# A change to a kernel

A Trainium2 kernel in raw Bass. Each change is traced through the code before it is run; then its result is given, and at the end why.

## The inputs

From the reference program:

~~~python
D_MODEL = 1024
BATCH = 1
SEQ = 1024
DEPTH = 2
DEC_BATCH = 8
DEC_SEQ = 8
PAST_LEN = 8192
PAGE_SIZE = 128
MLA_HEADS = 8
QK_NOPE = 64
QK_ROPE = 32
V_HEAD = 64
Q_LORA = 384
KV_LORA = 256
D_MLA = MLA_HEADS * V_HEAD
ROPE_THETA = 10000.0
ATTN_SCALE = (QK_NOPE + QK_ROPE) ** -0.5
Q_BLOCK = 128
D_CONV = 256
CONV_W = 3
R_HEADS = 4
R_HEAD = 64
D_R = R_HEADS * R_HEAD
W_LORA = 64
A_LORA = 64
SHIFT_W = 3 * D_R + W_LORA + A_LORA
GN_EPS = 64e-5
RMS_EPS = 1e-6
N_BRANCH = 3
SPLITS = (Q_LORA, KV_LORA, QK_ROPE, D_MLA,
          D_CONV, D_CONV, D_CONV, D_CONV,
          SHIFT_W, D_R,
          N_BRANCH * D_MODEL)
PROJ_W = Q_LORA + KV_LORA + QK_ROPE + D_MLA + 4 * D_CONV + SHIFT_W + D_R + N_BRANCH * D_MODEL
kernel_name = 'hybrid_mla_shortconv_rwkv7_step'
~~~

The reference program's inputs, by name, type and shape:

~~~text
x_prompt: float32 [1, 1024, 1024]
x_sample: float32 [8, 8, 1024]
cache_mla_ckv: float32 [2, 640, 128, 256]
cache_mla_kpe: float32 [2, 640, 128, 32]
state_conv: float32 [2, 8, 2, 256]
state_rwkv_shift: float32 [2, 8, 896]
state_rwkv: float32 [2, 8, 4, 64, 64]
page_table: int32 [8, 64]
c_prompt: float32 [1, 1024]
c_sample: float32 [8, 1024]
norm_g: float32 [2, 1024]
w_ada: float32 [2, 1024, 3072]
b_ada: float32 [2, 3072]
w_in: float32 [2, 1024, 6432]
q_norm_g: float32 [2, 384]
w_q_b: float32 [2, 384, 768]
kv_norm_g: float32 [2, 256]
w_uk: float32 [2, 256, 8, 64]
w_uv: float32 [2, 256, 8, 64]
w_mla_out: float32 [2, 512, 1024]
conv_w: float32 [2, 3, 256]
w_conv_out: float32 [2, 256, 1024]
rwkv_mu: float32 [2, 896]
rwkv_w0: float32 [2, 256]
rwkv_w2: float32 [2, 64, 256]
rwkv_a0: float32 [2, 256]
rwkv_a2: float32 [2, 64, 256]
rwkv_k_k: float32 [2, 256]
rwkv_k_a: float32 [2, 256]
rwkv_r_k: float32 [2, 4, 64]
rwkv_gn_g: float32 [2, 256]
rwkv_gn_b: float32 [2, 256]
w_rwkv_out: float32 [2, 256, 1024]
w_out: float32 [2, 1024, 1024]
final_norm_g: float32 [1024]
~~~

## The kernel

This version passes the check below. Parts that the changes do not touch are left out, as marked.

~~~python
from contextlib import ExitStack
import numpy as np
import concourse.bass as bass
from concourse import mybir
F32 = mybir.dt.float32
I32 = mybir.dt.int32
ALU = mybir.AluOpType
ACT = mybir.ActivationFunctionType
AX = mybir.AxisListType
P = 128
D_MODEL, SEQ, DEPTH = 1024, 1024, 2
BATCHES, STEPS = 8, 8
# ... lines 13 to 25 left out
KD = D_MODEL // P
# ... lines 27 to 44 left out
PROJ_W = COL_GM + 3 * D_MODEL
# ... lines 46 to 57 left out
def constants():
# ... lines 59 to 96 left out
    half = ROPE // 2
# ... lines 98 to 106 left out
    where, col = {}, 0
    for name, a in parts.items():
        where[name] = (col, a.shape[1])
        col += a.shape[1]
    return where, np.concatenate([a.astype(np.float32) for a in parts.values()], axis=1)
class Steps:
    def __init__(self, sem, names):
        self.sem, self.at, self.last = sem, {n: i + 1 for i, n in enumerate(names)}, 0
        assert len(self.at) == len(names)
# ... lines 116 to 127 left out
class Phase(ExitStack):
    made, retired, KEPT = 0, [], 3
    def __init__(self, nc, name):
        super().__init__()
        Phase.made += 1
        self.nc, self.name, self.sems, self.held = nc, f"{name}{Phase.made}", [], ExitStack()
    def sb(self, name, shape, dtype=F32, side="left"):
        return self.enter_context(self.nc.sbuf_tensor(f"{self.name}_{name}", shape, dtype, side=side))
    def bank(self, name, shape=(P, 512)):
        return self.enter_context(self.nc.psum_tensor(f"{self.name}_{name}", list(shape), F32))
# ... lines 138 to 149 left out
def keep_pace(pe, s, bank, n, width=256):
    for _ in range(n):
        pe.matmul(bank[:, 0:width], s.tab["ones"], s.tables[:, 0:width], start=True, stop=True)
def setup_shared(nc, ctx, ins, outs, table_where, tables):
# ... lines 154 to 163 left out
    s.ccol = sb("ccol", [P, KD, 32])
# ... lines 165 to 167 left out
    s.cq, s.ckv = s.latents[:, 0:3, :], s.latents[:, 3:5, :]
# ... lines 169 to 182 left out
    return s.vecs[:, a:a + w].unsqueeze(2).to_broadcast([P, w, n])
def by_batch(ap, cols):
    return ap[:, cols, 1:1 + BATCHES].unsqueeze(2).to_broadcast([P, BATCHES, STEPS])
def residual(s, k):
    return s.o_mla[:, k, :] if k < 4 else s.o_conv[:, k - 4, :] if k < 6 else s.o_rw[:, k - 6, :]
def residual_parts(s):
    return ((s.o_mla, 0, 4), (s.o_conv, 4, 2), (s.o_rw, 6, 2))
class Modulation:
# ... lines 191 to 199 stand in the diff
    def load(self, queue, t):
        if t < len(self.jobs):
            l, n = self.jobs[t]
            if t >= len(self.bufs):
                queue.wait_ge(self.tile_done, 4 * (t - len(self.bufs) + 1))
            src = self.s.ins["w_ada"][l].rearrange("(k p) n -> p k n", p=P)[:, :, n * self.WC:(n + 1) * self.WC]
# ... lines 206 to 229 stand in the diff
        bank = self.mod_bank if bank is None else bank
        l, n = self.jobs[t]
# ... lines 232 to 238 stand in the diff
        bank = self.mod_bank if bank is None else bank
        b = l * N_VECS + VECS["b_ada"][0]
        return dve.tensor_tensor(self.s.mod[l][:, j0:j1, :],
                                 bank[:, self.column(l, j0):self.column(l, j1)].rearrange("p (j b) -> p j b", b=1 + BATCHES),
                                 self.s.vecs[:, b + j0:b + j1].unsqueeze(2).to_broadcast([P, j1 - j0, 1 + BATCHES]), ALU.add)
    def gain(self, dve, l, done, count):
        gain, g = self.s.gain[l], l * N_VECS + VECS["norm_g"][0]
# ... lines 246 to 248 left out
def start(nc, s):
    xp = s.ins["x_prompt"][0]
    xs = s.ins["x_sample"].rearrange("b t d -> (b t) d")
    N_TILES, FIRST, N_ADA = SEQ // P + 1, 2 * P + 16 + P + DEPTH, 2 * Modulation.TILES // 3
    tokens = lambda i: (i * P, P) if i < SEQ // P else (SEQ, SAMPLE)
    shapes = {"rwkv_r_k": "h i -> (h i)", "conv_w": "j c -> (j c)"}
    with Phase(nc, "start") as ph:
        xrow = ph.sb("xrow", [P, N_TILES, D_MODEL])
        sq = ph.sb("sq", [P, D_MODEL])
# ... lines 258 to 262 left out
        craw = ph.sb("craw", [1 + BATCHES, D_MODEL])
        csil = ph.sb("csil", [1 + BATCHES, D_MODEL])
        page_ids = ph.sb("page_ids", [GROUP, N_PAGE_GROUPS], I32)
        page_ids_f = ph.sb("page_ids_f", [GROUP, N_PAGE_GROUPS])
        bufs = [ph.sb(f"ada{i}", [P, KD, Modulation.WC])[:] for i in range(3)]
        bufs += [a[:].rearrange("p k t -> p (k t)")[:, 0:KD * Modulation.WC].rearrange("p (k n) -> p k n", k=KD) for a in (s.cq, s.ckv)]
        ada = Modulation(ph, s, [(0, n + part) for n in range(N_ADA // 2) for part in (0, N_ADA // 2)], bufs, ph.sb("rows", [P, 2, Modulation.WC]))
        small, rb = ph.bank("small"), [ph.bank(f"rb{i}") for i in range(2)]
        xb = [[ph.bank(f"x{i}") for i in range(2)], rb]
        mod_banks = [ada.mod_bank, xb[0][0]]
# ... lines 273 to 281 left out
        with nc.Block() as block:
            @block.sync
            def _(sp):
# ... lines 285 to 293 left out
                for t in range(N_ADA):
                    ada.load(sp, t)
# ... lines 296 to 311 left out
            def _(pe):
# ... lines 313 to 337 left out
                def turn(t):
                    if t >= 4 and t % 2 == 0:
                        pe.wait_ge(modulated, 2 * t - 6)
                    ada.turn(pe, t, mod_banks[t // 2 % 2])
                dve_s.wait(pe, "c")
                ada.multiply(pe, 0)
                spread_roots()
                ada.multiply(pe, 1)
                turn(0)
# ... lines 347 to 349 left out
                turn(1)
                ada.multiply(pe, 2)
# ... lines 352 to 354 left out
                for t in range(3, N_ADA):
                    ada.multiply(pe, t)
                    turn(t - 1)
                turn(N_ADA - 1)
# ... lines 359 to 363 left out
            def _(act):
# ... lines 365 to 367 left out
                for i in range(N_TILES):
# ... lines 369 to 375 left out
                    act.activation(s.o_side[:, :, t0:t0 + n], turned_view[:, :, 0:n], ACT.Copy).then_inc(copied[1], 1)
                act.wait_ge(squared, N_TILES)
                act.activation(ms[:], ms[:], ACT.Sqrt, scale=1.0 / D_MODEL, bias=eps[:, 0:1]).then_inc(rooted, 1)
# ... lines 379 to 382 left out
                ada.copy_act(act, 0)
                for (bank, b0, n), tiles in zip(segments, (4, 8, 9)):
                    act.wait_ge(spread, tiles)
                    act.activation(rstd[:, b0:b0 + n], bank[:, 0:n], ACT.Copy).then_inc(kept, 1)
                ada.copy_act(act, 1)
                ada.copy_act(act, 2)
                for q in range(N_ADA // 2 - 1):
                    modulate_prompt(2 * q)
                    modulate_prompt(2 * q + 1)
                    ada.copy_act(act, 2 * q + 3)
                    if 2 * q + 4 < N_ADA:
                        ada.copy_act(act, 2 * q + 4)
                modulate_prompt(KD - 2)
            @block.vector
            def _(dve):
                dve.memset(eps[:], 1e-6)
                dve.memset(s.ccol[:], 0.0)
                dve.memset(ms[:], 0.0).then_inc(cleared, 1)
                for i in range(N_TILES):
# ... lines 402 to 404 left out
                    if i == 4:
                        pe_s.wait(dve, "c")
                        dve.wait_ge(cleared, 1)
                        dve_s.done(dve.tensor_copy(s.ccol[:, :, 0:1 + BATCHES],
# ... lines 409 to 416 left out
                def modulate_two(q):
                    two, gain, shift = slice(2 * q, 2 * q + 2), s.gain[0], s.mod[0]
                    dve.wait_ge(ada.row_used, 2 * q + 2)
                    ada.add_bias(dve, 0, 2 * q, 2 * q + 2, mod_banks[q % 2]).then_inc(modulated, 1)
                    ada.add_bias(dve, 0, KD + 2 * q, KD + 2 * q + 2, mod_banks[q % 2]).then_inc(modulated, 1)
# ... lines 422 to 467 left out
class WeightStream:
    NW, LONE, EARLY_GATES = 2, 3, 8
    def __init__(self, ph, s):
        self.s, self.ring = s, ph.sb("ring", [P, self.NW, KD, P])
        self.landed, self.apart_landed = [ph.sem(f"landed{i}") for i in range(self.NW)], ph.sem("apart_landed")
        self.chunks, self.first, total, self.apart = [], {}, [0] * self.NW, {}
        for l in range(DEPTH):
            for stage, chunks in (("mla", self.mla(l)), ("conv", self.w_in(l, COL_CB, 8)), ("rwp", self.w_in(l, COL_GM, self.EARLY_GATES) + self.w_in(l, COL_RW, 9)),
                                  ("gates", self.w_in(l, COL_GM + P * self.EARLY_GATES, 3 * KD - self.EARLY_GATES)), ("attn", self.attention(l)), ("merge", self.merge(l))):
                self.first[stage, l] = len(self.chunks)
                self.chunks += chunks
        self.landed_at = []
        lone = [self.first["mla", l] + self.LONE for l in range(DEPTH)]
        for c, pieces in enumerate(self.chunks):
            if c in lone:
                self.landed_at.append(16 * (lone.index(c) + 1))
            else:
                total[c % self.NW] += 16 * len(pieces)
                self.landed_at.append(total[c % self.NW])
    def rows(self, name, l):
        return self.s.ins[name][l].rearrange("(k p) n -> p k n", p=P)
    def w_in(self, l, col, n):
        return [[(0, 0, self.rows("w_in", l)[:, :, col + P * i:col + P * (i + 1)])] for i in range(n)]
    def mla(self, l):
        half = ROPE // 2
        of = lambda col, n: self.rows("w_in", l)[:, :, col:col + n]
# ... lines 494 to 496 left out
        half = ROPE // 2
# ... lines 498 to 508 left out
    def load(self, sp, c):
        if c < len(self.chunks):
            for k0, col, src in self.chunks[c]:
                if col is None:
                    dst = self.ring[:, c % self.NW, k0, :].rearrange("p (h n) -> p h n", h=HEADS)
                else:
                    dst = self.ring[:, c % self.NW, k0:k0 + src.shape[1], col:col + src.shape[2]]
# ... lines 516 to 525 left out
class Projection:
    def __init__(self, ph, s, stage, l, n_chunks, n_banks, skipped=0):
        self.n, self.stream, self.first = n_chunks, s.stream, s.stream.first[stage, l] + skipped
        self.banks = [ph.bank(f"b{i}") for i in range(n_banks)]
        self.multiplied, self.emptied = ph.sem("multiplied"), ph.sem("emptied")
# ... lines 531 to 555 left out
    def bank(self, n, g):
        return self.banks[(NG * n + g) % len(self.banks)]
# ... lines 558 to 560 left out
class TokenSums:
    def __init__(self, sb):
        self.all = sb("u_sums", [P, 5, KH_U, HALF_T])
        self.main, self.right, self.left, self.top, self.bottom = (self.all[:, i] for i in range(5))
# ... lines 565 to 572 left out
class PairProjection:
    def __init__(self, ph, s, sums, stage, l, firsts, banks, home=None, places=None):
        self.s, self.sums, self.stream, self.first = s, sums, s.stream, s.stream.first[stage, l]
        self.firsts, self.banks = firsts, banks
        home = ph.sb("pair_home", [P, 5 * KH_U * P + 6 * QUARTER_T])[:] if home is None else home
        sums_at, kept_at = places or ([j * KH_U * P for j in range(5)], [5 * KH_U * P + j * QUARTER_T for j in range(6)])
        self.w_sums = [home[:, a:a + KH_U * P].rearrange("p (k n) -> p k n", k=KH_U) for a in sums_at]
        self.w_main, self.w_top, self.w_low, self.w_right, self.w_left = self.w_sums
        self.kept1, self.kept2, self.both, self.common, self.rest1, self.rest2 = (home[:, a:a + QUARTER_T] for a in kept_at)
        self.made, self.copied, self.added, self.summed = (ph.sem(n) for n in ("p_made", "p_copied", "p_added", "p_summed"))
    def bank(self, i, j):
        return self.banks[(i + j) % 3][:, 0:QUARTER_T]
# ... lines 585 to 646 left out
    def keep_both(self, act, i):
# ... lines 648 to 650 left out
        act.activation(self.kept2, self.bank(i, 0), ACT.Copy).then_inc(self.copied, 1)
        act.wait_ge(self.made, 7 * i + 2)
        act.activation(self.kept1, self.bank(i, 1), ACT.Copy).then_inc(self.copied, 1)
# ... lines 654 to 714 left out
def project_mla(nc, s, l, u_sums, q_root):
    QA2, ROPE_CHUNK, N_SINGLE, N_PASSES = 0, 1, 2, 8
    with Phase(nc, "mla") as ph:
# ... lines 718 to 726 left out
        dst = (s.ckv, s.cq, s.o_mla[:, 0:2], s.o_mla[:, 2:4])
# ... lines 728 to 731 left out
        with nc.Block() as block:
# ... lines 733 to 763 left out
            def _(act):
# ... lines 765 to 778 left out
                for g, (t0, m) in enumerate(THIRDS):
                    to = s.cq[:, 2, t0:t0 + m]
                    pr.empty(act, QA2, g, to, ACT.Copy)
                    act.wait_ge(pr.emptied, g + 1)
                    act.activation(sq[:, 2, t0:t0 + m], to, ACT.Square).then_inc(squared, 1)
                for g, (h0, m) in enumerate(HALF_THIRDS):
                    act.wait_ge(pr.multiplied, NG * ROPE_CHUNK + g + 1)
                    for half in range(2):
                        op = act.activation(kraw[64:128, half * HALF_T + h0:half * HALF_T + h0 + m],
                                            pr.bank(ROPE_CHUNK, g)[64 * half:64 * half + 64, 0:m], ACT.Copy)
# ... lines 789 to 792 left out
                for k in range(2):
                    square(16, 3 + k, s.ckv[:, k])
# ... lines 795 to 808 left out
            def _(dve):
# ... lines 810 to 846 left out
                for k in range(2):
                    dve.scalar_tensor_tensor(out=s.ckv[:, k, :], in0=s.ckv[:, k, :], scalar=vec(s, "kv_norm_g", k), in1=rstd[:], op0=ALU.mult, op1=ALU.mult)
                pair.even_pass(dve, 6, out)
                pair.even_pass(dve, 7, out)
class LatentRows:
    N_TILES = SEQ // P + 1
    def __init__(self, ph, s, l):
        self.s, self.l = s, l
        self.row = ph.sb("lat_row", [P, 3, KV_LORA + ROPE])
        self.banks = [ph.bank(f"lat{i}") for i in range(3)]
        self.turned, self.copied = ph.sem("lat_turned"), ph.sem("lat_copied")
        self.stored = [ph.sem(f"lat_stored{i}") for i in range(3)]
    def tokens(self, i):
        return (i * P, P) if i < SEQ // P else (SEQ, SAMPLE)
    def turn(self, pe, tiles):
        s, banks = self.s, self.banks
        for i in tiles:
            t0, n = self.tokens(i)
            if i >= 3:
                pe.wait_ge(self.copied, i - 2)
            for k in range(2):
                pe.transpose(banks[i % 3][0:n, k * P:(k + 1) * P], s.ckv[:, k, t0:t0 + n], s.tab["ident"])
            pe.transpose(banks[i % 3][0:n, KV_LORA:KV_LORA + ROPE], s.kpe[64:96, t0:t0 + n],
                         s.tab["ident"][64:96, 64:96]).then_inc(self.turned, 1)
    def copy(self, dve, tiles):
        for i in tiles:
# ... lines 873 to 876 left out
            dve.tensor_copy(self.row[0:n, i % 3, :], self.banks[i % 3][0:n, 0:KV_LORA + ROPE]).then_inc(self.copied, 1)
    def store(self, sp, tiles):
        outs, l = self.s.outs, self.l
        for i in tiles:
            t0, n = self.tokens(i)
            if i < SEQ // P:
                ckv, kpe = outs["ckv_prompt"][l, 0, t0:t0 + n, :], outs["kpe_prompt"][l, 0, t0:t0 + n, :]
            else:
                ckv = outs["ckv_sample"][l].rearrange("b t c -> (b t) c")
                kpe = outs["kpe_sample"][l].rearrange("b t c -> (b t) c")
            sp.wait_ge(self.copied, i + 1)
            sp.dma_start(ckv, self.row[0:n, i % 3, 0:KV_LORA]).then_inc(self.stored[i % 3], 16)
            sp.dma_start(kpe, self.row[0:n, i % 3, KV_LORA:]).then_inc(self.stored[i % 3], 16)
# ... lines 890 to 892 left out
def project_conv(nc, s, l, u_sums, q_root):
    N_CHUNKS = 8
    with Phase(nc, "conv") as ph:
# ... lines 896 to 901 left out
        rows = ph.sb("rows", [2 * BATCHES, D_CONV])
# ... lines 903 to 905 left out
        turn, back = ph.bank("turn"), ph.bank("back")
# ... lines 907 to 920 left out
        with nc.Block() as block:
# ... lines 922 to 935 left out
            def _(pe):
                for i in range(N_CHUNKS):
                    if i < 3:
                        lat.turn(pe, range(3 * i, 3 * i + 3))
                    pr.products(pe, i)
                    if i == 2:
                        pe.wait_ge(state_in, 16)
                        for k in range(2):
                            mm = pe.transpose(turn[:, 16 * k:16 * k + 16], rows[:, k * P:(k + 1) * P], s.tab["ident"][0:16, 0:16])
# ... lines 945 to 952 left out
                keep_pace(pe, s, turn, 3)
                pe.wait_ge(pr.added, 8 * N_CHUNKS)
                keep_pace(pe, s, turn, 4)
# ... lines 956 to 965 left out
            def _(dve):
# ... lines 967 to 1003 left out
                dve_s.done(dve.tensor_copy(past_s[:, :, :, 0:2],
                                           turn[:, 0:32].rearrange("p (k b j) -> p k b j", k=2, j=2)), "state")
# ... lines 1006 to 1061 left out
def project_rwkv(nc, s, l, u_sums, raw_p, raw_s, rows, load_next):
# ... lines 1063 to 1068 left out
    with Phase(nc, "rwp") as ph:
# ... lines 1070 to 1073 left out
        turn, back = ph.bank("turn"), ph.bank("back")
# ... lines 1075 to 1088 left out
        with nc.Block() as block:
# ... lines 1090 to 1135 left out
            def _(act):
                for i in range(N_PASSES):
                    pair.keep_both(act, i)
                for n in range(pr.n):
                    for g, (t0, m) in enumerate(THIRDS):
# ... lines 1141 to 1146 left out
                        else:
                            act.wait_ge(pr.multiplied, NG * n + g + 1)
                            act.activation(raw_p[:, R - 1, 1 + t0:1 + SEQ], pr.bank(n, g)[:, 0:PROMPT_END], ACT.Copy)
                            act.activation(raw_s[:, R - 1, :, 1:], pr.bank(n, g)[:, PROMPT_END:m].rearrange("p (b t) -> p b t", t=STEPS),
                                           ACT.Copy).then_inc(pr.emptied, 1)
# ... lines 1152 to 1179 left out
class GateFiller:
    def __init__(self, ph, s, l, banks, orders):
        self.s, self.stream, self.first, self.banks, self.orders = s, s.stream, s.stream.first["gates", l], banks, orders
        self.steps = orders[0]
        self.ended, self.n_emptied = [], 0
        self.early = s.stream.EARLY_GATES
        self.jobs = [(n, g) for n in range(self.early, 3 * KD) for g in range(NG)]
        self.left = [(j, k) for j in range(len(self.jobs)) for k in range(KD)]
        self.stage = [ph.sb(f"gate_stage{i}", [P, THIRD]) for i in range(3)]
        self.multiplied, self.emptied = ph.sem("gate_multiplied"), ph.sem("gate_emptied")
        self.stored = [ph.sem(f"gate_stored{i}") for i in range(3)]
# ... lines 1191 to 1205 left out
    def empty(self, act, steps=None, name=None):
        before = [e for e in self.ended if steps is None or e < (self.orders.index(steps), steps.at[name])]
        for j in range(self.n_emptied, len(before)):
# ... lines 1209 to 1212 left out
            act.activation(self.stage[j % 3][:, 0:m], self.banks[j % 2][:, 0:m], ACT.Copy).then_inc(self.emptied, 1)
# ... lines 1214 to 1222 left out
    def all_stored(self, sp):
        for i in range(3):
            sp.wait_ge(self.stored[i], 16 * len(range(i, len(self.jobs), 3)))
class SampleRecurrence:
    def __init__(self, ph, s, raw, state, wa, rows, tiles):
        N = SAMPLE
        self.s, self.raw, self.state, self.wa = s, raw, state, wa
        self.merges = [m for m in MERGES if m < STEPS]
        dve_names = ["mix1", "mix2", "mix3", "kk_raw", "kk_sq", "state0", "state1", "scan", "before", "left", "am", "k_new1", "k_new",
                     "norm_max", "norm_inv", "kk", "b", "kt", "rt", "bh", "kh", "bp", "kp", "rk1", "rk",
                     "tok1", "pairs0", "pairs1", "pairs2", "pairs3", "inv_t1", "inv_t", "inv", "bonus"]
        pe_names = ["state0", "state1", "kk_norm", "lora", "bonus", "tok0", "tok1", "pairs", "inv"]
        for m in self.merges:
            dve_names += [f"below{m}", f"inv_t{m}"] + ([f"inv{m}"] if m != self.merges[-1] else [])
            pe_names += [f"below{m}", f"inv_t{m}"]
        dve_names += ["dv", "w_t", "u0", "v_spread", "us", "u", "u_spread", "decayed", "y", "ys", "new_state0", "new_state1",
                      "centred", "sq", "inv_std", "normed", "affine0", "affine1", "plus_bonus", "gated"]
        pe_names += ["dv", "w_t", "u0", "us", "u", "y_state", "y", "new_state0", "new_state1", "mean", "var"]
        act_names = ["tanh", "sig_w", "sig_a", "p", "p_inv", "p_before", "p_left", "norm", "tok0", "std"]
        self.D, self.E, self.A = (Steps(ph.sem("sample_" + n), names) for n, names in (("dve", dve_names), ("pe", pe_names), ("act", act_names)))
        short = lambda name: tiles[name][:].rearrange("p c n -> p (c n)")[:, 0:2 * N].rearrange("p (c n) -> p c n", c=2)
        self.mixed = tiles["mixed"][:].rearrange("p k n -> p (k n)")[:, 0:7 * N].rearrange("p (k n) -> p k n", k=7)
        self.kr = tiles["kr"][:].rearrange("p c r n -> p (c r n)")[:, 0:4 * N].rearrange("p (c r n) -> p c r n", c=2, r=2)
        self.th = tiles["th"][:, 0:N]
        self.sg, self.av, self.cum, self.before, self.left, self.pm, self.pinv = (short(n) for n in ("sg", "av", "cum", "before", "left", "pm", "pinv"))
        self.kk, self.k_new, self.b, self.tmp, self.tmp2, self.y = (short(n) for n in ("kk", "k_new", "b", "rk", "std", "y1"))
        self.bh, self.kh, self.bp, self.kp, self.bonus = (short(n) for n in ("bh", "kh", "bp", "kp", "bonus1"))
        self.tk, self.tv, self.tbp = tiles["tk"][0:N], tiles["tv"][0:N], tiles["tb"]
        self.ab, self.dk = ([tiles[n][0:N, p] for p in range(2)] for n in ("ab", "dk"))
        self.inv, self.inv_t, self.below, self.dv, self.u0, self.u = (tiles[n][0:N] for n in ("inv", "inv_t", "below", "dv", "u0", "u"))
        self.sq = tiles["inv"][:].rearrange("p h n -> p (h n)")[:, 0:2 * N].rearrange("p (c n) -> p c n", c=2)
        self.w_t, self.u_f = tiles["w_t"][:, 0], tiles["w_t"][:, 1]
        self.spread = rows[:].rearrange("n (h b i) -> n h b i", h=4, b=BATCHES)
        self.rows = rows[0:R_HEAD, :].rearrange("i (b h j) -> i b h j", b=BATCHES, h=R_HEADS)
# ... lines 1257 to 1405 left out
        A.done(act.activation(self.before, self.before, ACT.Exp, scale=-DECAY_RATE), "p_before")
# ... lines 1407 to 1430 left out
        mixed, cum, sg, before, left, pm, pinv = self.mixed, self.cum, self.sg, self.before, self.left, self.pm, self.pinv
# ... lines 1432 to 1555 left out
def recurrences(nc, s, l, raw, raw_s, state, state_s, wa, wa_in, rows, rows_in):
# ... lines 1557 to 1588 left out
    with Phase(nc, "rwkv") as ph:
        mixed = ph.sb("mixed", [P, 7, N])
        th = ph.sb("th", [64, N])
        sg, av, cum, before, left = (ph.sb(n, [P, 2, N]) for n in ("sg", "av", "cum", "before", "left"))
# ... lines 1593 to 1612 left out
        half = lambda bank, i: bank[:, 512 * i:512 * i + 512]
# ... lines 1614 to 1632 left out
        with nc.Block() as block:
# ... lines 1634 to 1646 left out
            def _(pe):
# ... lines 1648 to 1825 left out
                pe.wait_ge(gates.emptied, len(gates.jobs) - 1)
                keep_pace(pe, s, gates.banks[len(gates.jobs) % 2], 2)
                pe.wait_ge(gates.emptied, len(gates.jobs))
# ... lines 1829 to 2059 left out
        rows = sb("rows", [P, BATCHES * R_HEADS * R_HEAD])
# ... lines 2061 to 2069 left out
def prompt_attention(nc, s, l, q_lat, q_pe, pages):
    NT, NP = SEQ // P, HEADS // 2
    half = ROPE // 2
# ... lines 2073 to 2079 left out
    for a, (r, qt, i) in enumerate(tiles):
        first = sum(after_tile.get(x, 0) for x in range(a % 16))
        pieces_at[a] = [(r + 1, *p) for p in pieces[first:first + after_tile.get(a % 16, 0)]] if r + 1 < NP else []
        ring += pieces_at[a] + [("turn", a, f) for f in range(len(blocks(a)))]
    slot = {job: j for j, job in enumerate(ring)}
    with Phase(nc, "attn") as ph:
# ... lines 2086 to 2095 left out
        S = [ph.bank(f"s{i}", (P, 1024)) for i in range(2)]
# ... lines 2097 to 2105 left out
        with nc.Block() as block:
# ... lines 2107 to 2130 left out
            def _(pe):
# ... lines 2132 to 2136 left out
                def prologue(r, what, n):
# ... lines 2138 to 2151 left out
                    elif what == "k":
                        for k in range(2):
                            mm = pe.matmul(bank[:], stream.w(w, 3 + k), s.ckv[:, k, 512 * n:512 * (n + 1)], start=(k == 0), stop=(k == 1))
                    elif what == "v":
                        for y in range(4):
                            t = 4 * n + y
                            for k in range(2):
                                mm = pe.matmul(bank[:, y * P:(y + 1) * P], s.ckv[:, k, t * P:(t + 1) * P], stream.w(w, 5 + k),
# ... lines 2160 to 2186 left out
                def turns(a):
                    pe.wait_ge(normed, a + 1)
                    for f, four in enumerate(blocks(a)):
                        bank = ring_bank(("turn", a, f))
# ... lines 2191 to 2193 left out
                def outputs(a):
# ... lines 2195 to 2200 left out
                    pe.wait_ge(ring_read, slot[("turn", a + 1, len(blocks(a + 1)) - 1)] + 1)
# ... lines 2202 to 2224 left out
            def _(act):
                def keep(r, what, n):
# ... lines 2227 to 2229 left out
                    if what == "rope":
                        part, g = divmod(n, NG)
                        t0, m = THIRDS[g]
                        op = act.activation(raw[part][:, t0:t0 + m], bank[:, 0:m], ACT.Copy)
                    elif what == "q":
                        t0, m = THIRDS[n]
                        for i in range(2):
                            op = act.activation(q_t[x][i][0:NOPE, t0:t0 + m], bank[i * NOPE:(i + 1) * NOPE, 0:m], ACT.Copy)
                    elif what == "k":
                        if r == 1 and n == 0:
                            act.wait_ge(roped, 6)
                        for i in range(2):
                            op = act.activation(k_t[x][i][0:NOPE, 512 * n:512 * (n + 1)], bank[i * NOPE:(i + 1) * NOPE, :], ACT.Copy)
                    elif what == "v":
                        op = act.activation(v[x][:, 4 * n:4 * n + 4, :].rearrange("p t n -> p (t n)"), bank[:], ACT.Copy)
                    elif what == "uk":
                        op = act.activation(wuk_t[:].rearrange("n i k c -> n (i k c)"), bank[0:NOPE, :], ACT.Copy)
                    else:
                        for k in range(2):
                            op = act.activation(q_lat[:, k, :, 2 * r:2 * r + 2, :].rearrange("p b i t -> p i b t"),
                                                bank[:, 0:4 * SAMPLE].rearrange("p (i k b t) -> p k i b t", i=2, k=2, t=STEPS)[:, k], ACT.Copy)
                    op.then_inc(ring_read, 1)
                def exponential(a):
                    n = (tiles[a][1] + 1) * P
                    act.wait_ge(topped, a + 1)
                    if a >= 2:
                        act.wait_ge(ring_written, slot[("turn", a - 2, len(blocks(a - 2)) - 1)] + 1)
                    act.activation(probs[a % 2][:, 0:n], S[a % 2][:, 0:n], ACT.Exp, scale=ATTN_SCALE,
                                   bias=minus_top[:, a:a + 1], accum_out=total[:, a:a + 1]).then_inc(exped, 1)
                def keep_turned(a):
                    _, qt, i = tiles[a]
                    for f, four in enumerate(blocks(a)):
                        j = slot[("turn", a, f)]
                        n = len(four) * P
                        act.wait_ge(ring_written, j + 1)
                        act.activation(probs_t[:, a // 2 % 2, i, 4 * f * P:4 * f * P + n], R[j % 2][:, 0:n], ACT.Copy).then_inc(ring_read, 1)
# ... lines 2266 to 2343 left out
class PageRing:
    NS, NE, EARLY = 5, 4, 2
    def __init__(self, ph, s, l, q_lat):
        self.s, self.l = s, l
        self.size, self.size_pe = KEYS * KV_LORA, KEYS * ROPE
        q_flat = q_lat[:].rearrange("p k b h t -> p (k b h t)")
        latents = s.latents[:].rearrange("p k t -> p (k t)")
        self.probs = ph.sb("probs", [P, KEYS // 2 * P])
        self.first = ph.sb("first", [P, self.size])
        self.ckv = [self.first[:], None, None, latents[:, 0:self.size], s.o_side[:].rearrange("p k t -> p (k t)")[:, 0:self.size]]
        homes = [(self.probs, 0), (self.probs, self.size_pe), (q_flat, 0), (q_flat, self.size_pe),
                 (latents, self.size), (latents, self.size + self.size_pe)]
        self.kpe = [home[:, at:at + self.size_pe] for home, at in homes]
        self.c_in = [ph.sem(f"c_in{i}") for i in range(self.NS)]
        self.pe_in = [ph.sem(f"pe_in{i}") for i in range(self.EARLY + self.NE)]
        self.ckv_rows = s.ins["cache_mla_ckv"].rearrange("l n (p j) c -> (l n p) (j c)", j=KEYS)
        self.kpe_rows = s.ins["cache_mla_kpe"].rearrange("l n (p j) r -> (l n p) (j r)", j=KEYS)
    def two_more(self, ph):
        for i in (1, 2):
            self.ckv[i] = ph.sb(f"ckv{i}", [P, self.size])[:]
    def rows(self, a):
        return bass.IndirectOffsetOnAxis(ap=self.s.page_row[:, self.l, a:a + 1], axis=0)
    def load(self, pool, a):
        pool.indirect_dma_start(self.ckv[a % self.NS], None, self.ckv_rows, self.rows(a)).then_inc(self.c_in[a % self.NS], 16)
# ... lines 2368 to 2375 left out
def decode_attention(nc, s, l, q_lat, q_pe, q_rows, q_pe_rows, run, pages):
# ... lines 2377 to 2381 left out
    ckv, probs = pages.ckv, pages.probs
    u_flat = s.u[:].rearrange("p k t -> p (k t)")
    kt = [[u_flat[:, (2 * i + half) * HALF:(2 * i + half + 1) * HALF] for half in range(2)] for i in range(NT)]
    kt_pe = [s.kpe[:, i * pages.size_pe:(i + 1) * pages.size_pe] for i in range(NT)]
    new_c = s.o_rw[0:STEPS].rearrange("t k n -> t (k n)")[:, 0:BATCHES * KV_LORA].rearrange("t (b c) -> t b c", b=BATCHES)
    with Phase(nc, "dec") as ph:
# ... lines 2388 to 2399 left out
        S = ph.bank("s_bank", (P, 4 * 512))
# ... lines 2401 to 2410 left out
        with nc.Block() as block:
# ... lines 2412 to 2437 left out
            def _(pe):
# ... lines 2439 to 2445 left out
                def new_scores(batches):
                    for b in batches:
                        c = b * STEPS
                        for k in range(2):
                            pe.matmul(latent[0:NQ, c:c + STEPS], q_lat[:, k, b].rearrange("p h t -> p (h t)"),
                                      s.ckv[:, k, SEQ + c:SEQ + c + STEPS], start=(k == 0), stop=(k == 1))
# ... lines 2452 to 2506 left out
                def values(a):
# ... lines 2508 to 2510 left out
                    for j in range(KH):
                        if j % 4 == 0:
                            pe.wait_ge(probs_copied, 2 * a + j // 4 + 1)
                        for half in range(2):
                            mm = pe.matmul(O[64 * half:64 * half + NQ, 0:KV_LORA], probs_t[:, j * P + 64 * half:j * P + 64 * half + NQ],
                                           ckv[a % NS][:, half * HALF + j * KV_LORA:half * HALF + (j + 1) * KV_LORA], start=(j == 0), stop=(j == KH - 1))
# ... lines 2517 to 2532 left out
            def _(act):
                for k in range(2):
                    for i in range(4):
                        act.wait_ge(repeated, 4 * k + i + 1)
                        act.activation(q_rows[:, 4 * k + i].rearrange("p b q -> p (b q)"), S[:, 512 * i:512 * i + 512],
                                       ACT.Copy).then_inc(repeat_read, 1)
                new_dve.wait(act, "shifted")
                new_act.done(act.activation(x[:], x[:], ACT.Exp, scale=ATTN_SCALE), "exp")
                for a in range(G):
# ... lines 2542 to 2549 left out
                    if a == 0:
                        for y, bank in enumerate(new_banks):
                            act.wait_ge(new_valued, y + 1)
                            act.activation(o_all[0:NQ, 2 * y:2 * y + 2].rearrange("p b c -> p (b c)"), bank[0:NQ, :], ACT.Copy).then_inc(new_kept, 1)
                    for i in range(2):
# ... lines 2555 to 2557 left out
                        act.activation(probs_t[:, 512 * i:512 * i + 512], PT[i][:], ACT.Copy).then_inc(probs_copied, 1)
            @block.vector
            def _(dve):
                def turn_latent(a, half):
                    pages.wait(dve, a)
                    dve.transpose(kt[a % NT][half].rearrange("p (c j k) -> p j c k", c=BLOCKS, j=KH),
                                  ckv[a % NS][:, half * HALF:(half + 1) * HALF].rearrange("p (j c k) -> p j c k", c=BLOCKS, j=KH)).then_inc(turned, 1)
# ... lines 2565 to 2631 left out
def join_halves_and_lift(nc, s, l, run):
    top_all, total_all, o_all = run
    with Phase(nc, "lift") as ph:
# ... lines 2635 to 2639 left out
        turn = [ph.bank(f"turn{k}") for k in range(2)]
# ... lines 2641 to 2645 left out
        with nc.Block() as block:
# ... lines 2647 to 2652 left out
            def _(pe):
# ... lines 2654 to 2659 left out
                for k in range(2):
                    for b in range(BATCHES):
                        mm = pe.matmul(turn[k][:, b * NQ:(b + 1) * NQ], o_all[:, b, k * P:(k + 1) * P], weighted[:, b, :],
# ... lines 2663 to 2681 left out
            def _(dve):
# ... lines 2683 to 2695 left out
                for k in range(2):
                    pe_s.wait(dve, f"turned{k}")
                    dve_s.done(dve.tensor_copy(o_lat[:, k].rearrange("p h b t -> p b h t"),
                                               turn[k][:].rearrange("p (b h t) -> p b h t", h=HEADS, t=STEPS)), f"turned{k}")
# ... lines 2700 to 2703 left out
def attention(nc, s, l):
    with ExitStack() as keep:
        sb = lambda n, shape: keep.enter_context(nc.sbuf_tensor(f"att{l}_{n}", shape, F32))
        q_lat = sb("q_lat", [P, 2, BATCHES, HEADS, STEPS])
        q_pe = sb("q_pe", [P, BATCHES, HEADS, STEPS])
        q_rows = sb("q_rows", [P, BLOCKS, BATCHES, NQ])
        q_pe_rows = s.u[:].rearrange("p k t -> p (k t)")[:, KD * T - BATCHES * NQ:].rearrange("p (b q) -> p b q", b=BATCHES)
        run = (sb("top_all", [P, BATCHES]), sb("total_all", [P, BATCHES]), sb("o_all", [P, BATCHES, KV_LORA]))
        with Phase(nc, "page") as ph:
            pages = PageRing(ph, s, l, q_lat)
            prompt_attention(nc, s, l, q_lat, q_pe, pages)
            decode_attention(nc, s, l, q_lat, q_pe, q_rows, q_pe_rows, run, pages)
# ... lines 2716 to 2728 stand in the diff
        cq_flat = s.cq[:].rearrange("p k t -> p (k t)")
        acc, prod = (cq_flat[:, 3 * THIRD * i:3 * THIRD * (i + 1)].rearrange("p (i n) -> p i n", i=3) for i in range(2))
        Y = [ph.bank(f"y{i}") for i in range(NY)]
        gate_in = [ph.sem(f"gate_in{i}") for i in range(2)]
        sigmoid, made, used, added = (ph.sem(x) for x in ("sigmoid", "made", "used", "added"))
        products = [(n, g, br) for n in range(KD) for g in range(NG) for br in range(3)]
        PER = NG * 3
        gates = s.gates_dram.rearrange("(b n) p t -> n p b t", n=KD)
        with nc.Block() as block:
# ... lines 2738 to 2749 left out
                    s.stream.load(sp, first + n + s.stream.NW)
                sp.wait_ge(w_out_in, 16 * KD)
            @block.tensor
            def _(pe):
                for j, (n, g, br) in enumerate(products):
                    t0, m = THIRDS[g]
                    act_in, k_n, k0 = branches[br]
                    if j % PER == 0:
# ... lines 2758 to 2772 stand in the diff
                for n in range(KD):
                    act.wait_ge(gate_in[n % 2], 16 * (n // 2 + 1))
                    for br in range(3):
                        act.activation(sig[:, n % 2, br, :], sig[:, n % 2, br, :], ACT.Sigmoid).then_inc(sigmoid, 1)
                    if n == 0:
                        for t in range(4):
                            ada.load(act, t)
                    for t in tiles_at[n]:
                        ada.load(act, t + 4)
            @block.vector
            def _(dve):
                for j, (n, g, br) in enumerate(products):
                    t0, m = THIRDS[g]
                    if j % PER == 0:
                        for t in tiles_at[n]:
                            ada.copy(dve, t)
                    dve.wait_ge(sigmoid, 3 * n + br + 1)
                    dve.wait_ge(made, j + 1)
                    dve.tensor_tensor(prod[:, j % 3, 0:m], sig[:, n % 2, br, t0:t0 + m], Y[j % NY][:, 0:m], ALU.mult).then_inc(used, 1)
# ... lines 2792 to 2801 left out
                if jobs:
                    dve.wait_ge(ada.row_used, len(jobs))
                    ada.add_bias(dve, 0, 2 * KD, 3 * KD)
                    ada.add_bias(dve, 1, 0, 3 * KD).then_inc(modulated, 1)
                    dve.wait_ge(modulated, 1)
                    ada.gain(dve, 1, modulated, 1)
def output_projection(nc, s, l, merged, w_out):
    NB, ORDER, GROUPS = 5, (2, 0, 1), ((0, 384), (384, 256), (640, 448))
    jobs = [(g, n) for g in ORDER for n in range(KD)]
    widest = max(m for _, m in GROUPS)
    with Phase(nc, "out") as ph:
# ... lines 2813 to 2826 left out
        with nc.Block() as block:
            @block.sync
            def _(sp):
# ... lines 2830 to 2833 left out
                sp.wait_ge(added, len(jobs))
# ... lines 2835 to 2837 left out
            def _(pe):
# ... lines 2839 to 2844 left out
                for j, (g, n) in enumerate(jobs):
# ... lines 2846 to 2865 left out
            def _(dve):
# ... lines 2867 to 2893 left out
                for j, (g, n) in enumerate(jobs):
# ... lines 2895 to 2918 left out
                squares(len(jobs) - 1)
# ... lines 2920 to 2922 left out
            def _(act):
                def root(i):
# ... lines 2925 to 2929 left out
                    act.activation(rstd[:, i % 2, 0:m], sum_bank[i % 2][:, 0:m], ACT.Sqrt, scale=1.0 / D_MODEL, bias=eps[:, 0:1]).then_inc(rooted, 1)
# ... lines 2931 to 2938 left out
                for j, (g, n) in enumerate(jobs):
# ... lines 2940 to 2957 left out
def output_and_final_norm(nc, s, l, merged, w_out):
    NB, GROUPS = 4, ((0, 512), (512, 384), (896, 192))
    jobs = [(g, n) for g in range(len(GROUPS)) for n in range(KD)]
# ... lines 2961 to 2964 left out
    with Phase(nc, "out") as ph:
        tmp = ph.sb("tmp", [P, SAMPLE])
        sq = ph.sb("sq", [P, D_MODEL])
        row = ph.sb("row", [P, 2, D_MODEL])
        final_g = ph.sb("final_g", [P, D_MODEL])
# ... lines 2970 to 2972 left out
        rows_of = [ph.bank(f"rows{i}", (P, D_MODEL)) for i in range(2)]
# ... lines 2974 to 2977 left out
        with nc.Block() as block:
            @block.sync
            def _(sp):
                for g, (t0, m) in enumerate(GROUPS):
                    for part, k0, n in residual_parts(s):
                        sp.dma_start(part[:, :, t0:t0 + m], s.x_dram[k0:k0 + n, :, t0:t0 + m].rearrange("k p n -> p k n")).then_inc(x_in[g], 16)
                    if g == 0:
                        sp.dma_start(final_g[:], s.ins["final_norm_g"].rearrange("(o d) -> o d", o=1).to_broadcast([P, D_MODEL])).then_inc(g_in, 16)
                for i in range(n_tiles):
# ... lines 2987 to 2989 left out
                    sp.dma_start(dst, row[0:n, i % 2, :]).then_inc(stored[i % 2], 16)
# ... lines 2991 to 2993 left out
            def _(pe):
                def turn(i):
                    t0, n = tokens(i)
                    if i >= 2:
                        pe.wait_ge(scaled, i - 1)
                    for k in range(KD):
                        if i >= tiles_of(last)[0] and k in (0, KD - 1):
                            pe.wait_ge(added, KD * last + (KD if k else KD - 1))
                        mm = pe.transpose(rows_of[i % 2][0:n, k * P:(k + 1) * P], residual(s, k)[:, t0:t0 + n], s.tab["ident"])
                    mm.then_inc(turned, 1)
                for j, (g, n) in enumerate(jobs):
# ... lines 3005 to 3011 left out
                    if g and n % 2 and n // 2 < len(tiles_of(g - 1)):
                        if n == 1:
                            pe.wait_ge(added, KD * g)
                        turn(tiles_of(g - 1)[n // 2])
                for i in tiles_of(last):
                    turn(i)
            @block.vector
            def _(dve):
                def scale(i):
# ... lines 3021 to 3026 left out
                    dve.scalar_tensor_tensor(out=row[0:n, i % 2, :], in0=rows_of[i % 2][0:n, :], scalar=ms[0:n, i:i + 1], in1=final_g[0:n, :],
                                             op0=ALU.mult, op1=ALU.mult).then_inc(scaled, 1)
                dve.memset(eps[:], 1e-6).then_inc(eps_set, 1)
                for j, (g, n) in enumerate(jobs):
# ... lines 3031 to 3057 left out
            def _(act):
                act.wait_ge(eps_set, 1)
                for i in range(n_tiles):
# ... lines 3061 to 3066 left out
                    act.activation(ms[0:n, i:i + 1], ms[0:n, i:i + 1], ACT.Sqrt, scale=1.0 / D_MODEL, bias=eps[0:n, 0:1]).then_inc(rooted, 1)
def hybrid_decoder_step(nc, ins, outs, table_where):
    with ExitStack() as ctx, Phase(nc, "stream") as keep:
# ... lines 3070 to 3074 left out
        for l in range(DEPTH):
# ... lines 3076 to 3083 left out
            with nc.sbuf_tensor(f"merged{l}", [P, KD, T], F32) as merged, nc.sbuf_tensor(f"w_out{l}", [P, KD - 1, D_MODEL], F32) as w_out:
                w_out = [w_out[:, k, :] for k in range(KD - 1)] + [s.ckv[:].rearrange("p k t -> p (k t)")[:, 0:D_MODEL]]
# ... lines 3086 to 3096 left out
_OUTS = {"y_prompt": (1, SEQ, D_MODEL), "y_sample": (BATCHES, STEPS, D_MODEL),
# ... lines 3098 to 3103 left out
def kernel(**inputs):
# ... lines 3105 to 3113 left out
    outs = {name: nc.dram_tensor(f"out_{name}_dram", shape, F32, kind="ExternalOutput").ap() for name, shape in _OUTS.items()}
# ... lines 3115 to 3117 left out
~~~

## The check

Each version is built for the chip and then run in the instruction-level simulator with its race detector on. The run must end, and the outputs must be finite and agree with the reference within bounds. A version can fail by a data race, a semaphore race, a deadlock, NaN or inf, wrong values, a read of memory that it has not written, or a refusal by the build. The simulator fills memory that was never written with NaN and refuses most reads of bytes that still belong to an earlier tile.

## Change 1, to the kernel above

~~~diff
--- before.py
+++ after.py
@@ -191,9 +191,9 @@
     WC = 256
     TILES = 3 * D_MODEL // WC
     QUARTER = 32
-    def __init__(self, ph, s, jobs, bufs, rows):
-        self.s, self.jobs, self.bufs, self.rows = s, jobs, bufs, rows
-        self.row_bank = [ph.bank(f"row{i}") for i in range(2)]
+    def __init__(self, ph, s, jobs, bufs, rows, slots=2):
+        self.s, self.jobs, self.bufs, self.rows, self.slots = s, jobs, bufs, rows, slots
+        self.row_bank = [ph.bank(f"row{i}") for i in range(slots)]
         self.mod_bank = ph.bank("mod")
         self.w_in = [ph.sem(f"ada_in{i}") for i in range(len(bufs))]
         self.tile_done, self.row_copied, self.row_used = ph.sem("tile_done"), ph.sem("row_copied"), ph.sem("row_used")
@@ -206,24 +206,24 @@
             queue.dma_start(self.bufs[t % len(self.bufs)], src).then_inc(self.w_in[t % len(self.bufs)], 16)
     def multiply(self, pe, t):
         pe.wait_ge(self.w_in[t % len(self.bufs)], 16 * (t // len(self.bufs) + 1))
-        if t >= 2:
-            pe.wait_ge(self.row_copied, t - 1)
+        if t >= self.slots:
+            pe.wait_ge(self.row_copied, t - self.slots + 1)
         for k in range(KD):
             i = k % 4 * self.QUARTER
-            mm = pe.matmul(self.row_bank[t % 2][i:i + self.QUARTER, 0:self.WC], self.s.ccol[:, k, :], self.bufs[t % len(self.bufs)][:, k, :],
+            mm = pe.matmul(self.row_bank[t % self.slots][i:i + self.QUARTER, 0:self.WC], self.s.ccol[:, k, :], self.bufs[t % len(self.bufs)][:, k, :],
                            start=(k < 4), stop=(k >= 4))
             if k >= 4:
                 mm.then_inc(self.tile_done, 1)
     def copy(self, dve, t):
         dve.wait_ge(self.tile_done, 4 * (t + 1))
-        if t >= 2:
-            dve.wait_ge(self.row_used, t - 1)
-        dve.tensor_copy(self.rows[:, t % 2, :], self.row_bank[t % 2][:, 0:self.WC]).then_inc(self.row_copied, 1)
+        if t >= self.slots:
+            dve.wait_ge(self.row_used, t - self.slots + 1)
+        dve.tensor_copy(self.rows[:, t % self.slots, :], self.row_bank[t % self.slots][:, 0:self.WC]).then_inc(self.row_copied, 1)
     def copy_act(self, act, t):
         act.wait_ge(self.tile_done, 4 * (t + 1))
-        if t >= 2:
-            act.wait_ge(self.row_used, t - 1)
-        act.activation(self.rows[:, t % 2, :], self.row_bank[t % 2][:, 0:self.WC], ACT.Copy).then_inc(self.row_copied, 1)
+        if t >= self.slots:
+            act.wait_ge(self.row_used, t - self.slots + 1)
+        act.activation(self.rows[:, t % self.slots, :], self.row_bank[t % self.slots][:, 0:self.WC], ACT.Copy).then_inc(self.row_copied, 1)
     def column(self, l, j):
         return (l * 24 + j) * (1 + BATCHES)
     def turn(self, pe, t, bank=None):
@@ -232,7 +232,7 @@
         pe.wait_ge(self.row_copied, t + 1)
         for j in range(self.WC // P):
             col = self.column(l, n * (self.WC // P) + j)
-            mm = pe.matmul(bank[:, col:col + 1 + BATCHES], self.rows[:, t % 2, j * P:(j + 1) * P],
+            mm = pe.matmul(bank[:, col:col + 1 + BATCHES], self.rows[:, t % self.slots, j * P:(j + 1) * P],
                            self.s.tab["quarters"][:, 0:1 + BATCHES], start=True, stop=True)
         mm.then_inc(self.row_used, 1)
     def add_bias(self, dve, l, j0, j1, bank=None):
@@ -2716,13 +2716,13 @@
         join_halves_and_lift(nc, s, l, run)
 def merge_branches(nc, s, l, merged, w_out):
     branches = [(s.o_mla, 4, 0), (s.o_conv, 2, 4), (s.o_rw, 2, 6)]
-    NY, u_flat = 5, s.u[:].rearrange("p k t -> p (k t)")
+    NY, u_flat = 4, s.u[:].rearrange("p k t -> p (k t)")
     size = KD * Modulation.WC
     jobs = [(0, n) for n in range(2 * Modulation.TILES // 3, Modulation.TILES)] + [(1, n) for n in range(Modulation.TILES)] if l + 1 < DEPTH else []
     tiles_at = [range(min(max(3 * (n - 2), 0), len(jobs)), min(max(3 * (n - 1), 0), len(jobs))) for n in range(KD)]
     with Phase(nc, "merge") as ph:
         ada = Modulation(ph, s, jobs, [u_flat[:, i * size:(i + 1) * size].rearrange("p (k n) -> p k n", k=KD) for i in range(4)],
-                         u_flat[:, 4 * size:4 * size + 2 * Modulation.WC].rearrange("p (i n) -> p i n", i=2))
+                         s.ckv[:].rearrange("p k t -> p (k t)")[:, D_MODEL:D_MODEL + 3 * Modulation.WC].rearrange("p (i n) -> p i n", i=3), slots=3)
         modulated, w_out_in = ph.sem("modulated"), ph.sem("w_out_in")
         sig = ph.sb("sig", [P, 2, 3, T])
         first = s.stream.first["merge", l]
@@ -2758,15 +2758,16 @@
                         s.stream.wait(pe, first + n)
                         for t in tiles_at[n]:
                             ada.multiply(pe, t)
-                            if t:
-                                ada.turn(pe, t - 1)
+                        for t in tiles_at[n - 1] if n else ():
+                            ada.turn(pe, t)
                     if j >= NY:
                         pe.wait_ge(used, j - NY + 1)
                     for k in range(k_n):
                         mm = pe.matmul(Y[j % NY][:, 0:m], s.stream.w(first + n, k0 + k), act_in[:, k, t0:t0 + m], start=(k == 0), stop=(k == k_n - 1))
                     mm.then_inc(made, 1)
                 if jobs:
-                    ada.turn(pe, len(jobs) - 1)
+                    for t in tiles_at[KD - 1]:
+                        ada.turn(pe, t)
                 keep_pace(pe, s, ada.row_bank[0], 4)
             @block.scalar
             def _(act):
~~~

### Trace

1. The diff, in order.
 - `Modulation.__init__` gains `slots=2` and allocates `slots` row banks.
 - `multiply` uses `row_bank[t % slots]` and waits for `row_copied >= t - slots + 1`.
 - `copy` and `copy_act` use `rows[:, t % slots]` and `row_bank[t % slots]`, and wait on `row_used`.
 - `turn` reads `rows[:, t % slots]`.
 - `merge_branches`: `NY` goes from 5 to 4, rows move from the end of `u_flat` to `s.ckv` columns 1024 to 1791 as `[P, 3, 256]`, and `slots=3` is passed.
 - The PE loop multiplies `tiles_at[n]` and then turns `tiles_at[n - 1]`; the tail turns `tiles_at[KD - 1]`.

2. Phase start calls `Modulation` without `slots`. With 2, `t - slots + 1` is `t - 1` and every modulus is 2, so the code is the same as before. Its banks are row 2, mod 1, small 1, rb 2, x 2, which makes 8. Nothing moves there.

3. Do the PSUM banks fit in merge? Row 3, mod 1 and Y 4 make 8. Before it was 2 + 1 + 5 = 8. The Trainium skill's PSUM page gives 8 banks per partition, so the sum just fits. The semaphore count is unchanged.

4. Is the new rows view legal? T is SEQ + SAMPLE = 1024 + 64 = 1088, and `s.ckv` is `s.latents[:, 3:5, :]`, so its flat width is 2176. The slice ends at 1024 + 768 = 1792, inside it. Splitting 768 by `i=3` gives 256, the width that `tensor_copy` writes. It is SBUF fp32 on all 128 partitions, legal as a VectorE output and as a stationary operand of 128 columns.

5. Who else owns those bytes during merge? `w_out` ends with `s.ckv...[:, 0:D_MODEL]`, columns 0 to 1023. Rows begin at 1024, so they are disjoint. `acc` and `prod` are in `s.cq`, latents 0 to 2 only. The four weight buffers end at 4 * 2048 = 8192 of `u_flat`, untouched. The last users before merge are prompt attention, decode's new scores and the page ring's homes in `latents`; these belong to the phases of `attention`, and `join_halves_and_lift` runs its own block after them. The merge products read `s.o_mla`, `s.o_conv` and `s.o_rw`, not ckv. Layer 1 rewrites ckv in `project_mla`. Lines 2738 to 2749 and 3086 to 3096 are left out; no printed line puts live data in columns 1024 to 1791.

6. Tile ranges. `TILES` is 12, so for l = 0 jobs are (0, 8..11) and (1, 0..11), 16 in all. `tiles_at`: n=0 and n=1 empty, n=2 has 0..2, n=3 has 3..5, n=4 has 6..8, n=5 has 9..11, n=6 has 12..14, n=7 has 15. For l = 1 every range is empty, and `tiles_at[n - 1] if n else ()` yields nothing.

7. First trip, n=2. PE runs `multiply` 0, 1, 2 into banks 0, 1, 2 with no `row_copied` wait, then turns `tiles_at[1]`, which is empty. DVE at j=18 copies 0, 1, 2, waiting for `tile_done` 4, 8, 12; no `row_used` wait since t < 3. `row_copied` becomes 3. ACT loads 4, 5, 6 after `tile_done` 4, 8, 12, into the buffers of tiles 0, 1, 2.

8. n=3: is there a cycle? PE `multiply` 3, 4, 5 needs `row_copied` 1, 2, 3, all supplied by DVE at n=2, before anything at n=3. Then `turn` 0, 1, 2 raises `row_used` to 3. DVE `copy` 3 waits for `tile_done >= 16` and `row_used >= 1`; copies 4 and 5 need 2 and 3. PE reaches those turns without needing copies 3 to 5. Three slots exactly hold a group of three, and the circle does not form. In the other direction, PE starts at j=27 and DVE needs only `made` up to 27 before product 26 is consumed, which PE has already supplied.

9. Middle, n=5: tiles 9, 10, 11 need `row_copied` 7, 8, 9, given by copies 6..8 at n=4. Those copies needed `row_used` 4, 5, 6, given by turns 3..5 at PE's n=4, issued before that n's products. Turns 6..8 then follow and release copies 9..11.

10. Weights: `multiply` 3 uses buffer 3, loaded at n=0. `multiply` 7 at n=4 uses the load that ACT issues at n=3 after `tile_done >= 16`. ACT issues the three sigmoids of n before these loads, so DVE's products of n do not depend on the loads. At n=7, the asked tiles are past 15 and `load` skips them.

11. Last trip, n=7: `multiply` 15 needs `row_copied >= 13`; copies 12..14 at n=6 give 15. Turns 12..14 follow. `copy` 15 waits for `row_used >= 13`, met by `turn` 12. The tail turns 15 after `row_copied >= 16`. `row_used` ends at 16, the value that DVE awaits before `add_bias`. Every tile is turned once.

12. Overwrite of a row slot: `copy` t with `row_used >= t - 2` means that `turn` t - 3 is complete, the last reader of slot t % 3. Overwrite of a row bank: `multiply` t with `row_copied >= t - 2` means that copy t - 3 is complete. Each counter rises from one engine in order; the skill's TensorE page says that matmuls complete in program order. No wait can be met by another tile's increment.

13. Could `keep_pace` on `row_bank[0]` now race? Tile 15 uses 15 % 3 = 0, the same bank, where before it was bank 1. `turn(15)` has already waited for `row_copied >= 16`, so its copy out has finished. For l = 1 there is no reader of that bank.

14. Y with four banks: product j waits for `used >= j - 3`, so DVE has read product j - 4 from the same bank. j=4 waits for 1, j=71 for 68. DVE's read is `Y[j % NY]`, the same modulus. `prod` has its own three slots and did not depend on `NY` in any printed line.

15. Values: four 32-partition quadrants each get one `start=True` matmul (k < 4) and one accumulating (k >= 4). Bits are cleared per bank and quadrant, so the quadrants stay independent. `turn` writes `mod_bank` at up to 48 * 9 = 432 columns, each with its own start and no accumulation across groups; clearing bits leaves data, so deferring the turns changes nothing. The row data matches its tile at each slot.

16. Weighing: no step left a fault. The riskiest new access is the DVE write to `s.ckv` columns 1024 to 1791; it is kept off `w_out` by `[:, 0:D_MODEL]`, and slot reuse is closed by `dve.wait_ge(self.row_used, t - self.slots + 1)`. The remaining doubt is a hidden user of those columns. The version is expected to pass.

Verdict before the run: it passes the check (chance of passing: 92 in 100).

### Result

The version passed the check. It also gave the right result on a Trainium2 chip.

## Why change 1 passed

A near version failed with a data race:

~~~text
PsumBankConflict: PSUM bank conflict (core 0): DVE READ(merge12_row0) and the earlier PE WRITE(merge12_row0) both use PSUM bank 0, partitions 0-31, and nothing orders them: the earlier instruction is PE instruction #7327 and engine DVE is only synchronized with PE instructions through #7322.
Prior Instruction I-15008 :  PE Matmult out=[dt.float32@merge12_row0_set+256:[[512, 32], [1, 256]]] in=[dt.float32@u_set+3072:[[8704, 128], [1, 256]], dt.float32@ccol_set+128:[[256, 128], [1, 32]]] start_tensor_calc=False stop_tensor_calc=True tile_size=(128, 32) tile_position=(0, 0)  update:S[merge12_tile_done]++1
[cut]
~~~

From that version to this one (the hunks that bear on the fault; one other is left out):

~~~diff
--- before.py
+++ after.py
@@ -194,12 +194,8 @@
     def __init__(self, ph, s, jobs, bufs, rows, slots=2):
         self.s, self.jobs, self.bufs, self.rows, self.slots = s, jobs, bufs, rows, slots
-        self.row_bank = [ph.bank(f"row{i}") for i in range(2)]
+        self.row_bank = [ph.bank(f"row{i}") for i in range(slots)]
         self.mod_bank = ph.bank("mod")
         self.w_in = [ph.sem(f"ada_in{i}") for i in range(len(bufs))]
         self.tile_done, self.row_copied, self.row_used = ph.sem("tile_done"), ph.sem("row_copied"), ph.sem("row_used")
-    def row(self, t):
-        i = t % self.slots
-        bank, half = (i, 0) if self.slots == 2 else (i // 2, i % 2)
-        return self.row_bank[bank][:, half * self.WC:(half + 1) * self.WC]
     def load(self, queue, t):
         if t < len(self.jobs):
@@ -215,5 +211,5 @@
         for k in range(KD):
             i = k % 4 * self.QUARTER
-            mm = pe.matmul(self.row(t)[i:i + self.QUARTER, :], self.s.ccol[:, k, :], self.bufs[t % len(self.bufs)][:, k, :],
+            mm = pe.matmul(self.row_bank[t % self.slots][i:i + self.QUARTER, 0:self.WC], self.s.ccol[:, k, :], self.bufs[t % len(self.bufs)][:, k, :],
                            start=(k < 4), stop=(k >= 4))
             if k >= 4:
@@ -223,10 +219,10 @@
         if t >= self.slots:
             dve.wait_ge(self.row_used, t - self.slots + 1)
-        dve.tensor_copy(self.rows[:, t % self.slots, :], self.row(t)).then_inc(self.row_copied, 1)
+        dve.tensor_copy(self.rows[:, t % self.slots, :], self.row_bank[t % self.slots][:, 0:self.WC]).then_inc(self.row_copied, 1)
     def copy_act(self, act, t):
         act.wait_ge(self.tile_done, 4 * (t + 1))
         if t >= self.slots:
             act.wait_ge(self.row_used, t - self.slots + 1)
-        act.activation(self.rows[:, t % self.slots, :], self.row(t), ACT.Copy).then_inc(self.row_copied, 1)
+        act.activation(self.rows[:, t % self.slots, :], self.row_bank[t % self.slots][:, 0:self.WC], ACT.Copy).then_inc(self.row_copied, 1)
     def column(self, l, j):
         return (l * 24 + j) * (1 + BATCHES)
@@ -2721,5 +2717,5 @@
 def merge_branches(nc, s, l, merged, w_out):
     branches = [(s.o_mla, 4, 0), (s.o_conv, 2, 4), (s.o_rw, 2, 6)]
-    NY, u_flat = 5, s.u[:].rearrange("p k t -> p (k t)")
+    NY, u_flat = 4, s.u[:].rearrange("p k t -> p (k t)")
     size = KD * Modulation.WC
     jobs = [(0, n) for n in range(2 * Modulation.TILES // 3, Modulation.TILES)] + [(1, n) for n in range(Modulation.TILES)] if l + 1 < DEPTH else []
~~~

The change lets PE run a group of three `multiply` calls before any copy. With `slots=3`, tiles 0, 1 and 2 carry no `row_copied` wait, so PE fills tile 1 while DVE copies out tile 0. That is safe only if each slot has a PSUM bank of its own: `self.row_bank = [ph.bank(f"row{i}") for i in range(slots)]`, indexed by `t % self.slots`. `NY` falling to 4 pays for the third bank: 3 + 1 + 4 = 8.

The near version kept two row banks, and its `row` put slots 0 and 1 in the two halves of bank 0. The message shows PE writing `merge12_row0_set+256`, the second half, with `ccol_set+128`, which is k = 4, and weights at `u_set+3072`, which is buffer 1. The DVE read is likely `copy` of tile 0. It is ordered through #7322, and #7327 is five later: the k = 4 matmul of tile 1, if #7322 is the last of tile 0. Different columns do not help. The Trainium skill's PSUM page makes bank × quadrant the unit, and the message names the same unit, bank 0 with partitions 0-31. For reuse of one slot, `pe.wait_ge(self.row_copied, t - self.slots + 1)` supplies the order.

The trace in hindsight. The forecast was right. Steps 3 and 12 decided it: eight banks hold 3 + 1 + 4, and each slot's bank is rewritten only after copy t - 3. The trace did not state outright that neighbouring tiles in flight need different banks, though step 7 places tiles 0, 1 and 2 in banks 0, 1, 2. Step 5 rested partly on left-out lines for users of `s.ckv` columns 1024 to 1791; the pass and the right chip result settle that doubt for this version.

To carry over. When a ring of PSUM slots is deepened so that a matmul may run beside another engine's read of a neighbouring slot, check that the two slots differ in bank or in 32-partition quadrant, not merely in columns, and recount the eight banks.
